# A change to a kernel

A Trainium2 kernel in raw Bass. Each change is traced through the code before it is run; then its result is given, and at the end why.

## The inputs

From the reference program:

~~~python
D_MODEL = 1024
BATCH = 1
SEQ = 256
DEPTH = 1
EPS = 1e-6
ROPE_THETA = 500000.0
ROPE_FRACTION = 4
ROT_HEAD_DIM = 64
ROPE_DIM = ROT_HEAD_DIM // ROPE_FRACTION
Q_BLOCK = 128
MAX_POS_OFFSET = 2048
DA_HEADS = 4
DA_QK_DIM = 64
DA_V_DIM = 2 * DA_QK_DIM
DA_WIDTH = DA_HEADS * DA_V_DIM
DS_HEADS = 8
DS_KV_HEADS = 2
DS_HEAD_DIM = 64
DS_WIDTH = DS_HEADS * DS_HEAD_DIM
IDX_HEADS = 8
IDX_DIM = 64
TOPK_MAX = 256
MEM_TOKENS = 256
MEM_HEADS = 4
MEM_HEAD_DIM = 128
MEM_WIDTH = MEM_HEADS * MEM_HEAD_DIM
PEER_HEADS = 8
PEER_N_KEYS = 128
PEER_N_EXPERTS = PEER_N_KEYS * PEER_N_KEYS
PEER_QUERY_DIM = 128
PEER_HALF = PEER_QUERY_DIM // 2
PEER_TOPK = 16
PEER_CHUNK = 128
DA_Q_COLS = DA_HEADS * 2 * DA_QK_DIM
DA_K_COLS = DA_HEADS * 2 * DA_QK_DIM
DA_V_COLS = DA_WIDTH
DS_Q_COLS = DS_WIDTH
DS_K_COLS = DS_KV_HEADS * DS_HEAD_DIM
DS_V_COLS = DS_KV_HEADS * DS_HEAD_DIM
IX_Q_COLS = IDX_HEADS * IDX_DIM
IX_K_COLS = IDX_DIM
IX_W_COLS = IDX_HEADS
GATE_COLS = 2 * D_MODEL
def setup_inputs(seed=0):
    out = dict(first_inputs(seed))
    for name, value in second_inputs(seed + 1).items():
        if name != "x":
            out[name + "_2"] = value
    return out
def setup_inputs(seed=0):
    import zlib
    import numpy as np
    out = dict(_drawn_inputs(seed))
    spreads = {}
    factors = {'da_subln_g': 3.205,
     'gate_bias': 5.436,
     'norm_mem_g': 8.0,
     'mem_kv_norm_g': 6.952,
     'norm_ffn_g': 2.803,
     'ffn_conv_b_2': 8.0,
     'ple_gate_norm_2': 5.828,
     'rw_a0_2': 4.268,
     'rw_k_k_2': 3.586,
     'rw_k_a_2': 2.727,
     'rw_ln_w_2': 3.106,
     'rw_ln_b_2': 8.0,
     'mla_q_norm_2': 8.0,
     'mla_kv_norm_2': 4.988}
    for name, (base, spread) in spreads.items():
        noise = np.random.default_rng([zlib.crc32(name.encode()), seed]).standard_normal(out[name].shape)
        drawn = base * np.exp(spread * noise) if base else spread * noise
        out[name] = __import__('jax').numpy.asarray(drawn.astype(out[name].dtype))
    for name, factor in factors.items():
        out[name] = (out[name] * factor).astype(out[name].dtype)
    return out
~~~

## The kernel

This version passes the check below. Parts that the changes do not touch are left out, as marked.

~~~python
import math
from contextlib import ExitStack, contextmanager
import numpy as np
import concourse.bass as bass
from concourse import mybir
F32 = mybir.dt.float32
I32 = mybir.dt.int32
U32 = mybir.dt.uint32
F32R = mybir.dt.float32r
BF16 = mybir.dt.bfloat16
ALU = mybir.AluOpType
ACT = mybir.ActivationFunctionType
AX = mybir.AxisListType.X
P = 128
T = 256
TT = T // P
D = 1024
DC = D // P
# ... lines 19 to 23 left out
RING = 4
# ... lines 25 to 28 left out
POSITIONS_AT = 65 * T
# ... lines 30 to 32 left out
L = 64
# ... lines 34 to 51 left out
PARAM_AT = {}
# ... lines 53 to 59 left out
CONST_AT = {c: i for i, c in enumerate(CONSTS)}
# ... lines 61 to 90 left out
N_GROUPS = _g
# ... lines 92 to 95 left out
        self.make, self.made, self.base, self.total = make, None, 0, 0
    @property
    def sem(self):
        self.made = self.made or self.make()
        return self.made
    def up(self, by=1):
        self.total += by
        return self.sem
    def at(self, n):
        return self.base + n
class Normed:
    def __init__(self, source, gain, chunks=DC, size=D, ready=(), keys=()):
        self.source, self.gain, self.chunks, self.size = source, gain, chunks, size
        self.ready, self.keys = ready, keys
# ... lines 110 to 115 left out
        self.place, self.rows = place, rows
# ... lines 117 to 120 left out
        self.source, self.sem, self.value, self.keys = source, sem, value, ()
# ... lines 122 to 125 left out
        self.source, self.ready, self.keys = source, ready, keys
# ... lines 127 to 131 left out
        self.ready, self.join, self.clear = ready, join, clear
class Times:
    def __init__(self, place, factor, first, onto=None):
        self.place, self.factor, self.first, self.onto = place, factor, first, onto
class Applied:
    def __init__(self, place, by, gain, to):
        self.place, self.by, self.gain, self.to = place, by, gain, to
# ... lines 139 to 143 left out
        self.at, self.until, self.banks, self.late = None, None, (), 0
# ... lines 145 to 164 left out
        self.place, self.tiles, self.rot = place, tiles, rot
# ... lines 166 to 170 left out
        self.place, self.gate, self.conv, self.taps, self.bias = place, gate, conv, taps, bias
class Unit:
    def __init__(self, mode, at, slot, place, chunks, tile, count, block, source):
        self.mode, self.at, self.slot, self.place, self.chunks = mode, at, slot, place, chunks
        self.tile, self.count, self.block, self.source = tile, count, block, source
        self.end = (block + chunks * count) // HALF
class Kernel:
    def __init__(self, nc, ctx, dram, out):
# ... lines 179 to 182 left out
        self.hn = sb("hn", [P, DC, T])
# ... lines 184 to 191 left out
        self.bank = [ctx.enter_context(nc.psum_tensor(f"bank{i}", [P, 512], F32)) for i in range(8)]
# ... lines 193 to 195 left out
        self.used = ctx.enter_context(nc.semaphore("weights_used"))
        self.sent = 0
        self.split = 0
        self.taken = 0
# ... lines 200 to 203 left out
        self.fetched = Counter(
            lambda: ctx.enter_context(nc.semaphore("fetched")))
# ... lines 206 to 222 left out
    def counter(self, name):
        if name not in self.counters:
            self.counters[name] = Counter(
                lambda: self.ctx.enter_context(self.nc.semaphore(name)))
        s = self.counters[name]
        s.base = s.total
        return s
    def chain(self, eng, name):
        if name not in self.chains:
            self.chains[name] = Counter(
                lambda: self.ctx.enter_context(self.nc.semaphore(f"{name}_chain")))
        c = self.chains[name]
        def link(ins):
            ins.then_inc(c.up(), 1)
            eng.wait_ge(c.sem, c.total)
        return link
    def param(self, name, chunk=0):
        at = PARAM_AT[name] + chunk
        return self.params[:, at:at + 1]
    def const(self, name):
        return self.consts[:, CONST_AT[name], :]
    def at(self, first, chunks, width=T):
        return self.arena[:, first:first + chunks * width].rearrange("p (c t) -> p c t", c=chunks)
# ... lines 246 to 255 left out
    def send(self, sp, g, at, source, it=0, turn=0):
# ... lines 257 to 269 left out
        to = self.ring[:, at, :].rearrange("p (k m f) -> p k m f", k=k, f=P)
# ... lines 271 to 275 left out
        lo = (q - tile) * k if chunks == DC else 0
# ... lines 277 to 282 left out
        end = min(split // 2 + RING, N_GROUPS)
# ... lines 284 to 304 left out
        at = slice((n % HALF) * P, (n % HALF + 1) * P)
# ... lines 306 to 310 left out
        at = slice((n % HALF) * P, (n % HALF + count) * P)
# ... lines 312 to 314 left out
        self.nc.tensor.matmul(to, lh, rh, start=start, stop=False, **more)
        self.nc.tensor.matmul(to, lh, rl, start=False, stop=False, **more)
        return self.nc.tensor.matmul(to, ll, rh, start=False, stop=stop, **more)
# ... lines 318 to 352 left out
        taken = self.taken
        for name, mode, source, place in jobs:
# ... lines 355 to 365 left out
        self.taken = taken
# ... lines 367 to 385 left out
        squared = [self.hn if s is not also else self.at(0, DC) for s, _, _ in norms]
# ... lines 387 to 389 left out
        summed = [self.bank[6 if s is also or i and beside is not None else 7][:, 0:T]
                  for i, (s, _, _) in enumerate(norms)]
# ... lines 392 to 413 left out
        rows = sorted({normed(u) for u, unit in enumerate(units)
                       if unit.mode == "tm" and normed(u) is not None})
# ... lines 416 to 429 left out
        def end(u, h):
            unit = units[u]
            tiles = unit.count if unit.mode == "tm" else min(unit.count, 2 * h + 2)
            return -(-(unit.block + unit.chunks * tiles) // HALF)
# ... lines 434 to 478 left out
        for source, at, chunks, start, _, slot in sources:
# ... lines 480 to 488 left out
        for i, (_, start, u) in enumerate(norms):
# ... lines 490 to 680 left out
                            nc.tensor.matmul(self.bank[6][:, 0:T], self.const("ones"),
                                             norm.squares[:, c, :], start=c == 0,
                                             stop=c == left - 1)
                        for c in range(left):
                            ins = nc.tensor.matmul(summed[i], self.const("ones"),
                                                   squared[i][:, c, :], start=c == 0,
                                                   stop=c == left - 1)
                        ins.then_inc(sums.up(), 1)
        state = {"kept": False, "inputs": 0, "folds": 0, "act": None, "dve": None}
# ... lines 690 to 926 left out
        bank = [b[:, :].rearrange("p (c t) -> p c t", c=2) for b in banks]
        gate, conv = gated.gate[:, u % 2, :, :], gated.conv[:, u % 2, :, :]
        each = inverse.unsqueeze(1).broadcast_to([P, 2, T])
# ... lines 930 to 950 left out
        source, to = half
# ... lines 952 to 954 left out
    def norm(self, source, gain, to, chunks=DC, size=D, eps=EPS, tokens=T):
# ... lines 956 to 975 left out
                    nc.tensor.matmul(ps, self.const("ones"), sq[:, c % 2, 0:tokens], start=c == 0,
                                     stop=c == chunks - 1).then_inc(sums.up(), 1)
# ... lines 978 to 990 left out
        tables = self.at(at, 2)
        self.sin, self.cos = tables[:, 0, :], tables[:, 1, :]
        loaded, gains, first_landed, soon_landed, kept = (
            self.counter(s) for s in ("loaded", "gains_landed", "ones_landed", "soon_landed",
                                     "positions_kept"))
        got, spread, angles, sines, dots, weights, exps = (
            self.counter(s) for s in ("positions_float", "positions_spread", "angles", "sines_made",
                                     "short_sums", "values_spread", "exps_made"))
# ... lines 999 to 1013 left out
        ones = CONST_AT["ones"]
# ... lines 1015 to 1034 left out
            nc.tensor.matmul(self.bank[7][:, 0:T], self.consts[0:1, CONST_AT["ones"], :], row,
                             start=True, stop=True).then_inc(spread.up(), 1)
            pe.wait_ge(dots.sem, dots.at(1))
            nc.tensor.matmul(self.bank[6][:, 0:2], self.consts[0:1, CONST_AT["ones"], :],
                             dot[:, 0:2], start=True, stop=True).then_inc(weights.up(), 1)
# ... lines 1040 to 1100 left out
        loaded, got, spread, kept, folded, angles = (
            self.counter(s) for s in ("positions_loaded", "positions_float", "positions_spread",
                                     "positions_kept", "angles_folded", "angles"))
# ... lines 1104 to 1110 left out
        def spread_positions(pe, bank):
            pe.wait_ge(got.sem, got.at(1))
            nc.tensor.matmul(bank, self.consts[0:1, CONST_AT["ones"], :], row, start=True, stop=True)\
                .then_inc(spread.up(), 1)
# ... lines 1115 to 1149 left out
    def attention_steps(self, tag, groups, work, kept, stat, places, fill=None, lam=None):
        nc = self.nc
        scored, scaled, expd, turned, held, mixed, normed, faced, done = (
            self.counter(f"{tag}_{s}") for s in ("dense_scored", "scaled", "dense_expd", "dense_probs_turned",
                                                 "probs_kept", "dense_mixed_values", "heads_normed",
                                                 "heads_turned", "ds_attention_out"))
# ... lines 1156 to 1185 left out
            def mix(f):
                _, _, keys, _, _, values, bank, col = flat[f]
                pe.wait_ge(held.sem, held.at(f + 1))
                if f in starts and starts.index(f) >= apart:
                    pe.wait_ge(normed.sem, normed.at(starts.index(f) - apart + 1))
                dv = values[0].shape[1]
                for j in range(keys // P):
                    ins = nc.tensor.matmul(self.bank[bank][:, col:col + dv],
                                           pt[f % 2][:, j * P:(j + 1) * P], values[j],
                                           start=j == 0, stop=j == keys // P - 1)
                ins.then_inc(mixed.up(), 1)
# ... lines 1197 to 1484 left out
    def memory(self, kmem, vm, *segments):
        x = self.x
        q, out = self.at(12 * T, 4), self.at(16 * T, 4)
        work = self.at(24 * T, 8)
# ... lines 1489 to 1507 left out
    def peer_scores(self):
        nc = self.nc
        x, hn = self.x, self.hn
# ... lines 1511 to 1514 left out
        scored = self.counter("dense_scored")
# ... lines 1516 to 1539 left out
    def expert_scores(self, sc, at):
        nc = self.nc
        hn = self.hn
# ... lines 1543 to 1545 left out
        shifted, expd, weighed, spun = (self.counter(s) for s in
                                        ("shifted", "dense_expd", "weights_made", "dense_probs_turned"))
        side, turned, number, one, less = self.choice_views()
# ... lines 1549 to 1557 left out
        with nc.Block(no_gpsimd_drain=True) as block:
# ... lines 1559 to 1622 left out
            def _(dve):
# ... lines 1624 to 1628 left out
                made = self.choose_experts(dve, sc, at, chosen)
# ... lines 1630 to 1655 left out
    def choose_experts(self, dve, sc, at, chosen):
# ... lines 1657 to 1664 left out
        made = [0]
# ... lines 1666 to 1668 left out
        def best(four, some, of):
# ... lines 1670 to 1675 left out
            for rest in (0, 8):
                part = slice(rest, rest + 8)
# ... lines 1678 to 1743 left out
    def expert_weights(self, hot):
        nc = self.nc
        turned, number, one, less = self.choice_views()[1:]
# ... lines 1747 to 1752 left out
        each = step * batch
# ... lines 1754 to 1756 left out
        with nc.Block(no_gpsimd_drain=True) as block:
            @block.scalar
            def _(act):
                def subtract(it, b):
# ... lines 1761 to 1792 left out
            def _(dve):
# ... lines 1794 to 1811 left out
                def merge(it, b):
                    dve.wait_ge(crossed.sem, it * step + crossed.at(b + 1))
                    part = scores[:, :, bass.ds(it * each + b * batch, batch)]
# ... lines 1815 to 1877 left out
    def expert_sum(self, s_high, s_low):
# ... lines 1879 to 1887 left out
        with nc.Block(no_gpsimd_drain=True) as block:
# ... lines 1889 to 1936 left out
            def _(dve):
# ... lines 1938 to 1955 left out
                for b in range(DC // 2):
                    part = self.x[:, 2 * b:2 * b + 2, :]
# ... lines 1958 to 1984 left out
    def mla(self, segments):
        nc = self.nc
        x, hn = self.x, self.hn
# ... lines 1988 to 1990 left out
        work = self.at(54 * T, 8)
# ... lines 1992 to 2000 left out
        turned = Roped(lambda n, c: q[:, n:n + c, :], 16, self.const("rot_2"), scaled[:, 0, :],
# ... lines 2002 to 2021 left out
    def key_rope_steps(self, one, keys, cos, sin, part, bank):
# ... lines 2023 to 2045 left out
        def act_steps(act):
            for i in range(count):
                if i in (2, 4):
                    act.wait_ge(roped.sem, roped.at(1))
                    some = keys[64:96, 4 * i - 8:4 * i - 4, :]
# ... lines 2051 to 2054 left out
    def hybrid(self):
        nc = self.nc
        x, hn = self.x, self.hn
        free = [0]
        def place(chunks, width=T):
            at = free[0]
            free[0] += chunks * width
            assert free[0] <= HYBRID_ROOM - 2 * T
            return self.at(at, chunks, width)
        out, rw = place(8), place(15)
# ... lines 2065 to 2073 stand in the diff
        mixing = self.mixing_steps(rw, mixed, keep, bent)
        mixing.at, mixing.until, mixing.banks = "hyb_fm", "lora", (0, 1, 2, 3, 4, 5)
        self.products([("hyb_rw", "fm", h, lambda n, c: rw[:, n:n + c, :]),
                       ("hyb_fm", "fm", h, lambda n, c: qk[:, n:n + c, :]),
                       ("hyb_v", "tm", h, lambda h, n, c: v[:, h, n * P:(n + c) * P]),
                       ("lora", "fm", Held(mixed[:, 12:13, :], bent.sem, bent.at(1)),
                        lambda n, c: lora[:, n:n + c, :]),
# ... lines 2081 to 2096 stand in the diff
        ready, faded, done = (self.counter(s) for s in ("output_ready", "tokens_faded", "tokens_mixed"))
        order = [12, 13, 14] + list(range(12))
# ... lines 2099 to 2103 left out
        def act_steps(act):
            for i in range(count):
                if i == 0:
                    act.wait_ge(ready.sem, ready.at(1))
# ... lines 2108 to 2119 left out
        def dve_steps(dve):
            for i in range(count):
                if i == 0:
                    nc.vector.tensor_scalar(keep[:, 0:15], mu, -1.0, 1.0, ALU.mult, ALU.add)\
                        .then_inc(ready.up(), 1)
                if 0 <= i - 1 < len(order):
                    c = order[i - 1]
                    dve.wait_ge(faded.sem, faded.at(i))
                    nc.vector.scalar_tensor_tensor(
                        out=mixed[:, c, 1:T], in0=rw[:, c, 0:T - 1], scalar=mu[:, c:c + 1],
# ... lines 2130 to 2136 stand in the diff
        H = 8
        C = math.exp(-0.5)
        r_, k_, v_ = mixed[:, 0:4, :], mixed[:, 4:8, :], mixed[:, 8:12, :]
        sw, a = lora[:, 0:4, :], lora[:, 4:8, :]
        cum, kk, reset, grow = spare[:, 0:4, :], spare[:, 4:8, :], spare[:, 8, :], spare[:, 9:13, :]
# ... lines 2142 to 2155 stand in the diff
                def score(h):
                    r, c = 64 * (h % 2), h // 2
                    if h >= 4:
                        pe.wait_ge(soft.sem, soft.at(h - 3))
# ... lines 2160 to 2164 left out
                    nc.tensor.matmul(bank[:, P:T], k[r:r + 64, c, 0:P], q[r:r + 64, c, P:T],
                                     start=True, stop=True)
# ... lines 2167 to 2197 stand in the diff
                self.token_sums(pe, bt, 7).then_inc(ready.up(), 1)
                for t in range(TT):
# ... lines 2200 to 2203 left out
                    ins.then_inc(turned.up(), 1)
                for h in range(4, H):
                    score(h)
                pe.wait_ge(rooted.sem, rooted.at(1))
# ... lines 2208 to 2223 stand in the diff
                    nc.scalar.activation(sw[:, c, :], sw[:, c, :], ACT.Sigmoid,
                                         bias=self.param("rw_w0_2", c)).then_inc(opened.up(), 1)
                for c in range(4):
                    nc.scalar.activation(a[:, c, :], a[:, c, :], ACT.Sigmoid,
                                         bias=self.param("rw_a0_2", c)).then_inc(opened.up(), 1)
                for h in range(H):
                    act.wait_ge(scored.sem, scored.at(h + 1))
                    bank = self.bank[h % 4][:, 0:W]
                    nc.scalar.activation(z_(h), bank, ACT.Copy, scale=64 ** -0.5).then_inc(zs.up(), 1)
                    nc.scalar.activation(l_(h), bank, ACT.Abs, scale=64 ** -0.5).then_inc(soft.up(), 1)
                    if h == 3:
                        act.wait_ge(turned.sem, turned.at(1))
                        nc.scalar.activation(v_tm[:, 0, :], self.bank[5][:, :], ACT.Copy)\
                            .then_inc(kept_act.up(), 1)
                        act.wait_ge(shrunk.sem, shrunk.at(1))
                        self.wide_root(size, by_head).then_inc(rooted.up(), 1)
                        act.wait_ge(decay.sem, decay.at(1))
                        nc.scalar.activation(grow, cum, ACT.Exp, scale=C)
                        nc.scalar.activation(at, at, ACT.Exp, scale=-C).then_inc(decays.up(), 1)
                act.wait_ge(spread.sem, spread.at(1))
                nc.scalar.activation(rt, cum, ACT.Exp, scale=-C).then_inc(decays.up(), 1)
# ... lines 2245 to 2272 stand in the diff
                nc.vector.scalar_tensor_tensor(out=centre, in0=self.const("head_ones"),
                                               scalar=-1.0 / 64, in1=self.const("ident"),
                                               op0=ALU.mult, op1=ALU.add)
                dve.wait_ge(raised.sem, raised.at(4))
                nc.vector.tensor_tensor(bt, kk, kk, ALU.mult).then_inc(squared.up(), 1)
                link(nc.vector.memset(reset, 1.0))
                link(nc.vector.memset(reset.rearrange("p (n l) -> p n l", l=L)[:, :, 0:1], 0.0))
                dve.wait_ge(opened.sem, opened.at(4))
                for c in range(4):
# ... lines 2282 to 2284 left out
                    ins.then_inc(raised.up(), 1)
# ... lines 2286 to 2303 left out
                ins.then_inc(squared.up(), 1)
                dve.wait_ge(spread.sem, spread.at(1))
                for s, bank in self.banks(5):
                    ins = nc.vector.tensor_tensor(kk[:, s, :], kk[:, s, :], bank, ALU.mult)
                ins.then_inc(used.up(), 1)
                dve.wait_ge(used.sem, used.at(1))
                link(nc.vector.tensor_tensor(bt, kk, a, ALU.mult))
                dve.wait_ge(decays.sem, decays.at(1))
                link(nc.vector.tensor_tensor(bt, bt, grow, ALU.mult))
                link(nc.vector.tensor_tensor(kt, k_, grow, ALU.mult))
                link(nc.vector.scalar_tensor_tensor(
# ... lines 2315 to 2335 stand in the diff
        return flat.rearrange("p (h d) -> p h d", d=64), flat.rearrange("p (t f) -> p t f", t=TT)
    def token_sums(self, pe, source, bank):
# ... lines 2338 to 2345 left out
    def over_heads(self, pe, values, bank):
        for c in range(4):
            for t in range(TT):
                each = values[:, t, c * P:(c + 1) * P]
# ... lines 2350 to 2357 left out
        return ins
    def banks(self, bank):
# ... lines 2360 to 2366 stand in the diff
        y = A2.rearrange("p m i -> p (m i)").rearrange("p (t f) -> p t f", t=TT)
        squares = B2.rearrange("p m i -> p (m i)").rearrange("p (t f) -> p t f", t=TT)
        ups, incl, low, up, _, off, one = range(7)
        rows = [slice(64 * j, 64 * j + 64) for j in range(2)]
        def of(m, b):
            return m[:, 4 * b:4 * b + 4, :]
# ... lines 2373 to 2379 stand in the diff
                    ins = nc.tensor.matmul(bank(b, second)[r, c, :], lhs[r, 4 * b + c, :],
                                           rhs[r, 4 * b + c, :], start=True, stop=True)
# ... lines 2382 to 2475 left out
        load, spread_positions, bank_free, table_steps, turn = self.table_steps(
            1, self.tables, out[:, 0:2, :], out[0:1, 2, :], out[0:1, 3, :].bitcast(I32))
        made, kept, seconds, turned, stood = (
            self.counter(s) for s in ("products_made", "products_kept", "scores_kept", "turned",
                                     "turned_kept"))
        turns = {2: [(0, 0), (0, 1), (1, 0), (1, 1)], 4: [(2, 0), (2, 1)]}
        sources = at, bt, kt
# ... lines 2483 to 2490 stand in the diff
        def quarter(number, lo):
            return self.bank[number][:, lo:lo + T].rearrange("p (c i) -> p c i", c=4)
        by_act = [n for n, step in enumerate(steps) if step[2] is not None]
        def seconds_by(n, b):
            return 4 * by_act.index(n) + b + 1
# ... lines 2496 to 2505 stand in the diff
                        if n - 1 in by_act:
                            pe.wait_ge(seconds.sem, seconds.at(seconds_by(n - 1, latest)))
                        if n == 3 and b == 0:
                            pe.wait_ge(stood.sem, stood.at(4))
                        if n == 8 and b == 0:
                            pe.wait_ge(stood.sem, stood.at(6))
                            bank_free(pe)
# ... lines 2513 to 2527 stand in the diff
                        for p in range(2):
# ... lines 2529 to 2535 stand in the diff
                                                           start=False, stop=True)
                    for n in chunks:
                        last[n].then_inc(held.up(), 1)
                def within(t):
# ... lines 2540 to 2546 stand in the diff
                    ins.then_inc(inside.up(), 1)
                def move(n):
                    for c in range(4):
                        for r in rows:
                            ins = nc.tensor.matmul(quarter(7, T * (n - 1))[r, c, :], C[r, 4 * n + c, :],
                                                   state[n - 1][r, c, :], start=True, stop=True)
                    ins.then_inc(chained.up(), 1)
# ... lines 2554 to 2565 stand in the diff
                hold((2,))
# ... lines 2567 to 2574 left out
                read(3)
# ... lines 2576 to 2582 stand in the diff
            def _(sp):
                load(sp)
            @block.scalar
            def _(act):
# ... lines 2587 to 2602 stand in the diff
                                                 scale=self.param("rw_ln_w_2", c))\
                                .then_inc(scaled.up(), 1)
                    if n == 12:
                        turn(act)
# ... lines 2607 to 2613 stand in the diff
                    nc.scalar.activation(squares[:, t, :], y[:, t, :], ACT.Square)\
                        .then_inc(squared.up(), 1)
                    act.wait_ge(sized.sem, sized.at(t + 1))
                    some_sizes = size[:, 8 * t:8 * t + 8]
                    nc.scalar.activation(some_sizes, some_sizes, ACT.Sqrt).then_inc(rooted.up(), 1)
            @block.vector
# ... lines 2620 to 2630 stand in the diff
                            half = slice(n - 3, n - 1)
# ... lines 2632 to 2636 left out
                def end(n):
                    each = ends[:, :, 0].rearrange("p (c n) -> p c n", c=4)[:, :, n:n + 1]
                    return each.broadcast_to([P, 4, 64])
# ... lines 2640 to 2646 stand in the diff
                    return m[:, t, :].rearrange("p (h i) -> p h i", i=64)
                def measure(t):
                    each = size[:, 8 * t:8 * t + 8]
                    dve.wait_ge(squared.sem, squared.at(t + 1))
                    link(nc.vector.tensor_reduce(each, by_head(squares, t), AX, ALU.add))
                    link(nc.vector.tensor_scalar(each, each, 1.0 / 64, GN_EPS, ALU.mult, ALU.add))
                    nc.vector.reciprocal(each, each).then_inc(sized.up(), 1)
                def norm(t):
                    dve.wait_ge(rooted.sem, rooted.at(t + 1))
                    each = size[:, 8 * t:8 * t + 8].unsqueeze(2).broadcast_to([P, 8, 64])
                    nc.vector.tensor_tensor(by_head(y, t), by_head(y, t), each, ALU.mult)\
                        .then_inc(normed.up(), 1)
# ... lines 2659 to 2674 stand in the diff
                        join(0, rows[1])
                    dve.wait_ge(chained.sem, chained.at(n))
                    link(nc.vector.tensor_tensor(some, some, quarter(7, T * (n - 1)), ALU.add))
                    nc.vector.tensor_tensor(state[n], some, end(n), ALU.mult).then_inc(moved.up(), 1)
# ... lines 2679 to 2688 left out
    def last_norm(self, before, name):
        nc = self.nc
        x, hn = self.x, self.hn
        squares, sums, mean, root, gained, ready, stored = (
# ... lines 2693 to 2765 left out
def _constants():
# ... lines 2767 to 2775 left out
    made = {
# ... lines 2777 to 2860 left out
~~~

## The check

Each version is built for the chip and then run in the instruction-level simulator with its race detector on. The run must end, and the outputs must be finite and agree with the reference within bounds. A version can fail by a data race, a semaphore race, a deadlock, NaN or inf, wrong values, a read of memory that it has not written, or a refusal by the build. The simulator fills memory that was never written with NaN and refuses most reads of bytes that still belong to an earlier tile.

## Change 1, to the kernel above

~~~diff
--- before.py
+++ after.py
@@ -2065,9 +2065,10 @@
         gate, bonus, rt = place(4), place(4), place(4)
         at, bt, kt, ends = place(4), place(4), place(4), place(16, 4)
         v_tm, folded, centre = place(TT, 512), place(7, L), place(1, P)
+        v, work = place(TT, 512), place(16, 3 * P)
         start = free[0]
         mixed, keep, lora = place(15), place(1, 16)[:, 0, :], place(8)
-        qk, v, work = place(8), place(TT, 512), place(16, 3 * P)
+        qk = place(8)
         h = Twice(x, "final_norm_g", "attn_norm_2.0",
                   work.rearrange("p a b -> p (a b)")[:, 0:8 * T].rearrange("p (c t) -> p c t", t=T))
         bent = self.counter("lora_inputs_bent")
@@ -2081,16 +2082,17 @@
                        ("lora_g", "fm", Held(mixed[:, 13:15, :], bent.sem, bent.at(2)),
                         lambda n, c: gate[:, n:n + c, :])],
                       whole=x, beside=mixing)
-        self.branches(qk[:, 0:4, :], qk[:, 4:8, :], v, out[:, 0:4, :], work, mixed, lora, bonus, rt, at,
+        self.branches(qk[:, 0:4, :], qk[:, 4:8, :], work, mixed, lora, bonus, rt, at,
                       bt, kt, ends, v_tm, rw, folded, centre[:, 0, :])
         free[0] = start
-        tm = [place(TT, 512) for _ in range(3)] + [v_tm]
+        tm = [self.at(8 * T + n * TT * 512, TT, 512) for n in range(3)] + [v_tm]
         inverse, qb, qk_ = place(16, L), place(16, L), place(16, L)
         tnv, ta, gain = place(TT, 512), place(16, L), place(4)
         size = place(1, 16)[:, 0, :]
-        slots = [place(16, L) for _ in range(5)]
+        slots = [place(16, L) for _ in range(3)]
+        slots += [hn[:, n:n + 4, :].rearrange("p c (m i) -> p (c m) i", i=L) for n in (0, 4)]
         self.recurrence(at, bt, kt, rt, tm, inverse, qb, qk_, tnv, ta, slots, folded, bonus, gate, gain,
-                        ends, size, out[:, 4:8, :])
+                        ends, size, v, work, out[:, 0:4, :], out[:, 4:8, :])
         return out
     def mixing_steps(self, rw, mixed, keep, bent):
         nc = self.nc
@@ -2130,7 +2132,7 @@
                         in1=mixed[:, c, 1:T], op0=ALU.mult, op1=ALU.add).then_inc(done.up(), 1)
                 yield
         return Steps(count, pe_steps, act_steps, dve_steps)
-    def branches(self, q, k, v, out, work, mixed, lora, bonus, rt, at, bt, kt, ends, v_tm, spare,
+    def branches(self, q, k, work, mixed, lora, bonus, rt, at, bt, kt, ends, v_tm, spare,
                  folded, centre):
         nc = self.nc
         W = 3 * P
@@ -2142,14 +2144,12 @@
         size = spare[:, 13, 0:16]
         by_head, by_token = self.spread_views(rt)
         z_, l_ = (lambda h: work[:, h, :]), (lambda h: work[:, 8 + h, :])
-        names = ("dense_scored", "scores_kept", "softplus_parts", "exps_made", "parts_scaled", "bent_parts",
-                 "sums_made", "shifted", "dense_expd", "dense_mixed_values", "ds_attention_out", "gates_open",
+        names = ("dense_scored", "scores_kept", "softplus_parts", "exps_made", "gates_open",
                  "weights_made", "squares_ready", "square_sums_ready", "mean_ready", "root_ready",
-                 "values_spread", "sizes_used", "short_sums", "choice_made", "turned", "turned_act",
-                 "turned_dve")
-        (scored, zs, soft, eased, logged, logs, summed, argued, expd, mixes, taken, opened, raised,
-         squared, ready, shrunk, rooted, spread, used, decay, decays, turned, kept_act, kept_dve) = (
-            self.counter(s) for s in names)
+                 "values_spread", "sizes_used", "short_sums", "turned", "turned_act", "turned_dve")
+        (scored, zs, soft, eased, opened, raised, squared, ready, shrunk, rooted, spread, used, decay,
+         turned, kept_act, kept_dve) = (self.counter(s) for s in names)
+        decays = self.counter("choice_made")
         with nc.Block(no_gpsimd_drain=True) as block:
             @block.tensor
             def _(pe):
@@ -2167,31 +2167,6 @@
                     nc.tensor.matmul(bank[:, T:W], keep, own, start=True, stop=False)
                     nc.tensor.matmul(bank[:, T:W], k[r:r + 64, c, P:T], q[r:r + 64, c, P:T],
                                      start=False, stop=True).then_inc(scored.up(), 1)
-                def suffix(h):
-                    pe.wait_ge(logs.sem, logs.at(h + 1))
-                    if h < 4:
-                        pe.wait_ge(soft.sem, soft.at(h + 5))
-                    else:
-                        pe.wait_ge(argued.sem, argued.at(h - 3))
-                    bank, l = self.bank[h % 4], l_(h)
-                    suf = self.const("suffix")
-                    nc.tensor.matmul(bank[:, 0:P], suf, l[:, 0:P], start=True, stop=True)
-                    nc.tensor.matmul(bank[:, P:T], suf, l[:, P:T], start=True, stop=False)
-                    nc.tensor.matmul(bank[:, P:T], self.const("ones"), l[:, T:W], start=False,
-                                     stop=True)
-                    nc.tensor.matmul(bank[:, T:W], suf, l[:, T:W], start=True, stop=True)\
-                        .then_inc(summed.up(), 1)
-                def mix(h):
-                    pe.wait_ge(expd.sem, expd.at(h + 1))
-                    if h % 2 == 0 and h >= 4:
-                        pe.wait_ge(taken.sem, taken.at(h // 2 - 1))
-                    r, w = 64 * (h % 2), z_(h)
-                    bank = self.bank[(4, 7)[h // 2 % 2]]
-                    vh = lambda j: v[:, j, 64 * h:64 * h + 64]
-                    nc.tensor.matmul(bank[r:r + 64, 0:P], vh(0), w[:, 0:P], start=True, stop=True)
-                    nc.tensor.matmul(bank[r:r + 64, P:T], vh(0), w[:, P:T], start=True, stop=False)
-                    nc.tensor.matmul(bank[r:r + 64, P:T], vh(1), w[:, T:W], start=False, stop=True)\
-                        .then_inc(mixes.up(), 1)
                 for h in range(4):
                     score(h)
                 pe.wait_ge(squared.sem, squared.at(1))
@@ -2208,16 +2183,9 @@
                 pe.wait_ge(kept_act.sem, kept_act.at(1))
                 pe.wait_ge(kept_dve.sem, kept_dve.at(1))
                 self.over_heads(pe, by_token, 5).then_inc(spread.up(), 1)
-                for h in range(4):
-                    suffix(h)
                 pe.wait_ge(squared.sem, squared.at(2))
                 pe.wait_ge(used.sem, used.at(1))
                 self.head_sums(pe, sw, 5).then_inc(ready.up(), 1)
-                for h in range(4, H):
-                    suffix(h)
-                pe.wait_ge(shrunk.sem, shrunk.at(1))
-                for h in range(H):
-                    mix(h)
             @block.scalar
             def _(act):
                 for c in range(4):
@@ -2245,28 +2213,13 @@
                 for h in range(H):
                     act.wait_ge(soft.sem, soft.at(h + 1))
                     nc.scalar.activation(l_(h), l_(h), ACT.Exp, scale=-1.0).then_inc(eased.up(), 1)
-                for h in range(H):
-                    act.wait_ge(eased.sem, eased.at(h + 1))
-                    nc.scalar.activation(l_(h), l_(h), ACT.Ln, bias=1.0).then_inc(logged.up(), 1)
                 for j in range(2):
                     r, own = slice(64 * j, 64 * j + 64), CONST_AT["up_strict"]
                     nc.scalar.activation(folded[r, 0:6, :], self.consts[r, own:own + 6, r], ACT.Copy)
                     nc.scalar.activation(folded[r, 6, :], self.const("ident")[r, r], ACT.Copy)
-                for h in range(H):
-                    act.wait_ge(argued.sem, argued.at(h + 1))
-                    nc.scalar.activation(z_(h), z_(h), ACT.Exp).then_inc(expd.up(), 1)
             @block.vector
             def _(dve):
                 link = self.chain(dve, "dve")
-                def softplus(h):
-                    dve.wait_ge(zs.sem, zs.at(h + 1))
-                    dve.wait_ge(logged.sem, logged.at(h + 1))
-                    nc.vector.scalar_tensor_tensor(out=l_(h), in0=z_(h), scalar=0.0, in1=l_(h),
-                                                   op0=ALU.max, op1=ALU.add).then_inc(logs.up(), 1)
-                def argue(h):
-                    dve.wait_ge(summed.sem, summed.at(h + 1))
-                    nc.vector.tensor_tensor(z_(h), z_(h), self.bank[h % 4][:, 0:W], ALU.subtract)\
-                        .then_inc(argued.up(), 1)
                 for c in range(4):
                     nc.vector.tensor_scalar(kk[:, c, :], k_[:, c, :], self.param("rw_k_k_2", c), None,
                                             ALU.mult).then_inc(raised.up(), 1)
@@ -2315,21 +2268,12 @@
                     out=at.rearrange("p c t -> p (c t)"), in0=kk.rearrange("p c t -> p (c t)"),
                     scalar=-1.0, in1=at.rearrange("p c t -> p (c t)"), op0=ALU.mult, op1=ALU.mult))
                 dve.wait_ge(decays.sem, decays.at(2))
-                nc.vector.tensor_copy(ends[:, :, 0].rearrange("p (c n) -> p c n", c=4),
-                                      rt.rearrange("p c (n l) -> p c n l", l=L)[:, :, :, L - 1])
-                for h in range(H + 2):
-                    if h < H:
-                        softplus(h)
-                    if h >= 2:
-                        argue(h - 2)
+                link(nc.vector.tensor_copy(ends[:, :, 0].rearrange("p (c n) -> p c n", c=4),
+                                           rt.rearrange("p c (n l) -> p c n l", l=L)[:, :, :, L - 1]))
                 link(nc.vector.tensor_tensor(rt, rt, r_, ALU.mult))
                 dve.wait_ge(ready.sem, ready.at(2))
                 for s, bank in self.banks(5):
                     nc.vector.tensor_tensor(bonus[:, s, :], bank, v_[:, s, :], ALU.mult)
-                for c in range(H // 2):
-                    dve.wait_ge(mixes.sem, mixes.at(2 * c + 2))
-                    nc.vector.tensor_copy(out[:, c, :], self.bank[(4, 7)[c % 2]][:, 0:T])\
-                        .then_inc(taken.up(), 1)
     @staticmethod
     def spread_views(chunks):
         flat = chunks.rearrange("p c t -> p (c t)")
@@ -2360,7 +2304,7 @@
         return [(slice(2 * b, 2 * b + 2),
                  self.bank[bank + b][:, :].rearrange("p (c t) -> p c t", c=2)) for b in range(2)]
     def recurrence(self, at, bt, kt, rt, tm, W, qb, qk, tnv, ta, slots, folded, bonus, gate, gain,
-                   ends, size, out):
+                   ends, size, v, work, dense, out):
         nc = self.nc
         A, B, C, A2, B2 = slots
         at_tm, b_tm, k_tm, v_tm = tm
@@ -2373,7 +2317,7 @@
         def masked(i):
             return folded[:, i, :].unsqueeze(1).broadcast_to([P, 4, L])
         def bank(b, second):
-            return self.bank[2 * b + second][:, 0:T].rearrange("p (c i) -> p c i", c=4)
+            return self.bank[b][:, second * T:second * T + T].rearrange("p (c i) -> p c i", c=4)
         def product(b, second, lhs, rhs):
             for c in range(4):
                 for r in rows:
@@ -2483,8 +2427,13 @@
         held, chained, moved, inside, inside_kept, outside, joined, squared, sized, rooted, normed, \
             scaled = (self.counter(s) for s in (
                 "sums_made", "state_read", "state_moved", "parts_turned", "outputs_kept",
-                "dense_mixed_values", "gained", "squares_ready", "mean_ready", "root_ready",
+                "output_ready", "gained", "squares_ready", "mean_ready", "root_ready",
                 "values_spread", "parts_scaled"))
+        logged, logs, summed, argued, expd, mixes, taken = (self.counter(s) for s in (
+            "softplus_parts", "bent_parts", "dense_scored", "shifted", "dense_expd",
+            "dense_mixed_values", "ds_attention_out"))
+        heads, wide = 8, 3 * P
+        z_, l_ = (lambda h: work[:, h, :]), (lambda h: work[:, 8 + h, :])
         done = len(steps)
         state = [A[:, 4 * n:4 * n + 4, :] for n in range(3)]
         some = A[:, 12:16, :]
@@ -2496,10 +2445,36 @@
         with nc.Block(no_gpsimd_drain=True) as block:
             @block.tensor
             def _(pe):
+                def suffix(h):
+                    pe.wait_ge(logs.sem, logs.at(h + 1))
+                    if h >= 2:
+                        pe.wait_ge(argued.sem, argued.at(h - 1))
+                    bank, l = self.bank[6 + h % 2], l_(h)
+                    suf = self.const("suffix")
+                    nc.tensor.matmul(bank[:, 0:P], suf, l[:, 0:P], start=True, stop=True)
+                    nc.tensor.matmul(bank[:, P:T], suf, l[:, P:T], start=True, stop=False)
+                    nc.tensor.matmul(bank[:, P:T], self.const("ones"), l[:, T:wide], start=False,
+                                     stop=True)
+                    nc.tensor.matmul(bank[:, T:wide], suf, l[:, T:wide], start=True, stop=True)\
+                        .then_inc(summed.up(), 1)
+                def mix(h):
+                    pe.wait_ge(expd.sem, expd.at(h + 1))
+                    if h % 2 == 0 and h >= 4:
+                        pe.wait_ge(taken.sem, taken.at(h // 2 - 1))
+                    r, w = slice(64 * (h % 2), 64 * (h % 2) + 64), z_(h)
+                    bank = self.bank[4 + h // 2 % 2]
+                    vh = lambda j: v[:, j, 64 * h:64 * h + 64]
+                    nc.tensor.matmul(bank[r, 0:P], vh(0), w[:, 0:P], start=True, stop=True)
+                    nc.tensor.matmul(bank[r, P:T], vh(0), w[:, P:T], start=True, stop=False)
+                    nc.tensor.matmul(bank[r, P:T], vh(1), w[:, T:wide], start=False, stop=True).then_inc(mixes.up(), 1)
                 for n, (make, _, _) in enumerate(steps):
                     for b in range(4):
                         if n in pairs and b % 2:
                             continue
+                        if b == 2 and 0 <= n - 3 < heads:
+                            suffix(n - 3)
+                        if b == 2 and 0 <= n - 6 < heads:
+                            mix(n - 6)
                         latest = b + (1 if n in pairs else 0)
                         if n:
                             pe.wait_ge(kept.sem, kept.at(4 * (n - 1) + latest + 1))
@@ -2513,15 +2488,14 @@
                         for ins in make(b) if n in pairs else [make(b)]:
                             ins.then_inc(made.up(), 1)
                     for j, (i, t) in enumerate(turns.get(n, [])):
-                        if n - 1 in by_act:
-                            pe.wait_ge(seconds.sem, seconds.at(seconds_by(n - 1, j)))
                         for c in range(4):
                             ins = nc.tensor.transpose(
-                                self.bank[2 * j + 1][:, c * P:(c + 1) * P],
+                                self.bank[4 + j][:, c * P:(c + 1) * P],
                                 sources[i][:, c, t * P:(t + 1) * P], self.const("ident"))
                         ins.then_inc(turned.up(), 1)
                     if n == 5:
-                        spread_positions(pe, self.bank[7][:, 0:T])
+                        pe.wait_ge(stood.sem, stood.at(6))
+                        spread_positions(pe, self.bank[5][:, 0:T])
                 def hold(chunks):
                     last = {}
                     for c in range(4):
@@ -2529,7 +2503,7 @@
                             for n in chunks:
                                 t, r = n // 2, rows[n % 2]
                                 each = slice(64 * (2 * c + p), 64 * (2 * c + p) + 64)
-                                to = quarter(1 + 2 * n, 0)[rows[p], c, :]
+                                to = quarter(4 + n, 0)[rows[p], c, :]
                                 nc.tensor.matmul(to, b_tm[r, t, each], tnv[r, t, each], start=True,
                                                  stop=False)
                                 last[n] = nc.tensor.matmul(to, k_tm[r, t, each], v_tm[r, t, each],
@@ -2540,7 +2514,7 @@
                     for h in range(8):
                         each, m = slice(64 * h, 64 * h + 64), 4 * (2 * t + h % 2) + h // 2
                         for r in rows:
-                            to = self.bank[4 * t][r, each]
+                            to = self.bank[t][r, each]
                             nc.tensor.matmul(to, qb[r, m, :], tnv[r, t, each], start=True, stop=False)
                             ins = nc.tensor.matmul(to, qk[r, m, :], v_tm[r, t, each], start=False,
                                                    stop=True)
@@ -2554,12 +2528,13 @@
                 def read(n):
                     for c in range(4):
                         for p in range(2):
-                            ins = nc.tensor.matmul(quarter(2 + 4 * p, T * (n // 2))[rows[n % 2], c, :],
+                            ins = nc.tensor.matmul(quarter(2 + p, T * (n // 2))[rows[n % 2], c, :],
                                                    rt[rows[p], c, L * n:L * n + L],
                                                    state[n - 1][rows[p], c, :], start=True, stop=True)
                     ins.then_inc(outside.up(), 1)
                 pe.wait_ge(kept.sem, kept.at(4 * (done - 1) + 2))
                 pe.wait_ge(seconds.sem, seconds.at(seconds_by(by_act[-1], 3)))
+                pe.wait_ge(taken.sem, taken.at(heads // 2))
                 hold((0, 1))
                 within(0)
                 pe.wait_ge(kept.sem, kept.at(4 * (done - 1) + 4))
@@ -2576,7 +2551,7 @@
                 for t in range(TT):
                     pe.wait_ge(normed.sem, normed.at(t + 1))
                     for c in range(4):
-                        ins = nc.tensor.transpose(self.bank[1 + 2 * t][:, c * P:(c + 1) * P],
+                        ins = nc.tensor.transpose(self.bank[4 + t][:, c * P:(c + 1) * P],
                                                   y[:, t, c * P:(c + 1) * P], self.const("ident"))
                     ins.then_inc(turned.up(), 1)
             @block.sync
@@ -2587,16 +2562,26 @@
                 for c in range(4):
                     nc.scalar.activation(bonus[:, c, :], bonus[:, c, :], ACT.Identity,
                                          bias=self.param("rw_ln_b_2", c)).then_inc(scaled.up(), 1)
+                for h in range(heads):
+                    nc.scalar.activation(l_(h), l_(h), ACT.Ln, bias=1.0).then_inc(logged.up(), 1)
                 stands = 0
                 for n, (_, _, second) in enumerate(steps):
                     for b in range(4) if second is not None else ():
-                        act.wait_ge(made.sem, made.at(4 * n + b + 1))
+                        act.wait_ge(kept.sem, kept.at(4 * n + b + 1))
                         second(b).then_inc(seconds.up(), 1)
                     for j, (i, t) in enumerate(turns.get(n, [])):
                         stands += 1
                         act.wait_ge(turned.sem, turned.at(stands))
-                        nc.scalar.activation(tm[i][:, t, :], self.bank[2 * j + 1][:, :], ACT.Copy)\
+                        nc.scalar.activation(tm[i][:, t, :], self.bank[4 + j][:, :], ACT.Copy)\
                             .then_inc(stood.up(), 1)
+                    if 0 <= n - 4 < heads:
+                        act.wait_ge(argued.sem, argued.at(n - 4 + 1))
+                        nc.scalar.activation(z_(n - 4), z_(n - 4), ACT.Exp).then_inc(expd.up(), 1)
+                    if n in (8, 10, 12, 14):
+                        c = n // 2 - 4
+                        act.wait_ge(mixes.sem, mixes.at(2 * c + 2))
+                        nc.scalar.activation(dense[:, c, :], self.bank[4 + c % 2][:, 0:T],
+                                             ACT.Copy).then_inc(taken.up(), 1)
                     if n == 4:
                         for c in range(4):
                             nc.scalar.activation(gain[:, c, :], gate[:, c, :], ACT.Copy,
@@ -2607,7 +2592,7 @@
                         nc.scalar.activation(self.small[:, T:T + 1], self.const("ones")[:, 0:1], ACT.Sqrt)
                 for t in range(TT):
                     act.wait_ge(inside.sem, inside.at(t + 1))
-                    nc.scalar.activation(y[:, t, :], self.bank[4 * t][:, :], ACT.Copy)\
+                    nc.scalar.activation(y[:, t, :], self.bank[t][:, :], ACT.Copy)\
                         .then_inc(inside_kept.up(), 1)
                 for t in range(TT):
                     act.wait_ge(joined.sem, joined.at(t + 1))
@@ -2620,11 +2605,22 @@
             def _(dve):
                 self.dve_wait = dve.wait_ge
                 link = self.chain(dve, "dve")
-                tables = table_steps(dve, self.bank[7][:, 0:T])
+                tables = table_steps(dve, self.bank[5][:, 0:T])
                 for n, (_, take, _) in enumerate(steps):
                     for b in range(4):
                         dve.wait_ge(made.sem, made.at(4 * n + b + 1))
                         take(b).then_inc(kept.up(), 1)
+                        if b == 0 and 0 <= n - 1 < heads:
+                            h = n - 1
+                            dve.wait_ge(logged.sem, logged.at(h + 1))
+                            nc.vector.scalar_tensor_tensor(out=l_(h), in0=z_(h), scalar=0.0, in1=l_(h),
+                                                           op0=ALU.max, op1=ALU.add)\
+                                .then_inc(logs.up(), 1)
+                        if b == 2 and 0 <= n - 4 < heads:
+                            h = n - 4
+                            dve.wait_ge(summed.sem, summed.at(h + 1))
+                            nc.vector.tensor_tensor(z_(h), z_(h), self.bank[6 + h % 2][:, 0:wide],
+                                                    ALU.subtract).then_inc(argued.up(), 1)
                         if n == 4 and b == 3 or n >= 6 and b % 2:
                             next(tables, None)
                         if n in (3, 5) and b == 3:
@@ -2640,7 +2636,7 @@
                 def join(t, r):
                     for p in range(2):
                         part = y[r, t, :].rearrange("p (c q i) -> p c q i", q=2, i=64)[:, :, p, :]
-                        ins = nc.vector.tensor_tensor(part, part, quarter(2 + 4 * p, T * t)[r, :, :],
+                        ins = nc.vector.tensor_tensor(part, part, quarter(2 + p, T * t)[r, :, :],
                                                       ALU.add)
                     ins.then_inc(joined.up(), 1)
                 def by_head(m, t):
@@ -2659,16 +2655,16 @@
                 def leave(t):
                     now = slice(t * P, t * P + P)
                     dve.wait_ge(turned.sem, turned.at(6 + t + 1))
-                    faces = self.bank[1 + 2 * t][:, :].rearrange("p (c t) -> p c t", c=4)
+                    faces = self.bank[4 + t][:, :].rearrange("p (c t) -> p c t", c=4)
                     link(nc.vector.tensor_tensor(out[:, :, now], faces, gain[:, :, now], ALU.mult))
                     nc.vector.tensor_tensor(out[:, :, now], out[:, :, now], bonus[:, :, now], ALU.add)
                 dve.wait_ge(held.sem, held.at(1))
-                nc.vector.tensor_tensor(state[0], quarter(1, 0), end(0), ALU.mult)\
+                nc.vector.tensor_tensor(state[0], quarter(4, 0), end(0), ALU.mult)\
                     .then_inc(moved.up(), 1)
                 for n in (1, 2):
                     dve.wait_ge(moved.sem, moved.at(n))
                     dve.wait_ge(held.sem, held.at(n + 1))
-                    link(nc.vector.tensor_tensor(some, state[n - 1], quarter(1 + 2 * n, 0), ALU.add))
+                    link(nc.vector.tensor_tensor(some, state[n - 1], quarter(4 + n, 0), ALU.add))
                     if n == 2:
                         dve.wait_ge(outside.sem, outside.at(1))
                         dve.wait_ge(inside_kept.sem, inside_kept.at(1))
~~~

### Trace

1. Inventory, in diff order.
- `hybrid`: `v` and `work` move before `start`; `tm[0..2]` go to arena 8T onward; two slots go to `hn`; the call arguments change.
- `branches`: `v` and `out` dropped, semaphore names rezipped, `suffix`, `mix`, Ln, `softplus`, `argue`, final Exp and `out` copies removed; the `ends` copy gets `link`.
- `recurrence`: products move to bank b, halves 0:256 and 256:512. Seven counters are added and `outside` is renamed.
- PE: `suffix` on banks 6/7, `mix` on banks 4/5, turns on 4+j, positions on 5, `hold` on 4+n, `within` on t, `read` on 2+p, final transposes on 4+t.
- ACT: Ln, Exp and `dense` copies added; seconds wait on `kept`.
- DVE: softplus and argue added, bank numbers changed.

2. Space, in words per partition. Before `start`: out 2048, rw 3840, gate/bonus/rt 3072, at/bt/kt 3072, ends 64, v_tm 1024, folded 448, centre 128, totalling 13696. The new v and work add 1024+6144, giving 20864. First phase: 3840+16+2048+2048 = 7952, ending at 28816, as before. Second phase: inverse/qb/qk_ 3072, tnv/ta/gain 3072, size 16, slots 3072 = 9232, ending at 30096. The old second phase ended at 28048, so the peak grows by 1280 words. The assert against `HYBRID_ROOM - 2 * T` has its constant left out; no refusal is shown.

3. Do the relocated tiles overlap live data? `tm` spans 2048..5119, inside rw at 2048..5887. rw is `spare` in `branches` (kk, cum, reset, grow), and `recurrence` does not receive it. Each `hn` slot has 4*256 = 1024 = 16*64 elements, and strides 256 and 64 merge to `(c m)`. hn feeds products before `branches`; no printed recurrence line reads it as hn. Dense goes to out chunks 0..3, while table scratch and `leave` use chunks 4..7. work and v lie below the reset `start`, so z, l and v survive. Closed.

4. `branches` names: 16 strings for 16 variables, plus `decays` from "choice_made". In order, scored takes dense_scored, opened gates_open, raised weights_made, decay short_sums, kept_dve turned_dve. Call and definition both have 15 arguments. PE `score(h)` for h>=4 still waits `soft.at(h-3)`. The head_sums into bank 5 still waits `used`. The `ends` copy is linked before `rt` is overwritten. Printed users of removed names are all gone.

5. Can ACT and DVE meet in one product bank now that the halves share it? DVE waits `made.at(4n+b+1)`, takes, and increments kept. ACT waits `kept.at(4 * n + b + 1)` before `second(b)`. For n=1, b=0 that is kept 5. PE at n=2 rewrites bank 0 only after kept 5 and that second. For pairs, `latest` is b+1 and covers both banks. PSUM forbids two engines in one bank and quadrant at once, the Trainium skill's PSUM page states; these waits separate them.

6. Does start=True in one half damage the other? Only has_written bits clear, not data (same page), and `product` runs single start/stop matmuls. No accumulation across halves is printed. `suffix` and `mix` keep each accumulating pair adjacent.

7. Turns at n=2 use banks 4..7. `suffix(0)` enters bank 6 at n=3, b=2, after n=3, b=0 waited `stood.at(4)`. Turns at n=4 use 4 and 5, covered by the same wait. Positions enter bank 5 at n=5 after `stood.at(6)`. `mix(0)` enters bank 4 at n=6, also after stood 6. `mix(2)` enters bank 5 at n=8, b=2, after `bank_free(pe)` at b=0. All are ordered.

8. Head pipeline, h=0: logged 1 up front, logs 1 at DVE n=1, suffix at PE n=3, argued 1 at DVE n=4, expd 1 at ACT n=4, mix at PE n=6. Middle, h=4: suffix at n=7 waits argued 3 (DVE n=6); mix at n=10 waits taken 1 (ACT n=8, itself on mixes 2 from PE n=7). Last, h=7: logs 8 at n=8, suffix n=10 waits argued 6 (n=9), argued 8 at n=11, expd 8 at n=11, mix at n=13. taken 4 at ACT n=14 waits mixes 8. The z rewrite in argue follows softplus through logs and summed. No backward wait appears.

9. Could the tables generator close a cycle? Its first call is at DVE n=4, b=3, after kept 20. If it waits for positions, PE must finish n=5: kept up to 20, logs 3 (DVE n=3), argued 1 (DVE n=4, b=2), stood 6 (ACT n=4), and got 1, which `spread_positions` waits for. Each but got 1 is earlier than that call. ACT stood 6 comes before its Exp wait. Likely closed; where got is raised is left out. The bodies of the takes, which may use `self.dve_wait`, are left out.

10. Does the loop reach n=14? `len(steps)` is left out; the printed `if n == 12` shows only intent for 12. PE later needs `taken.at(heads // 2)` = 4, so a list shorter than 15 would hang. Nothing printed shows that it is shorter.

11. Tail banks. `hold((0, 1))` writes 4 and 5 after taken 4. `hold((2,))` writes 6 and `move` writes 7; argued 7 and 8 were reached through expd 7 and 8. `within` writes banks 0 and 1 after kept +2 for t=0 and the last seconds. `read` uses 2 and 3 at columns 0 (n=1) or 256 (n=2, 3). While DVE joins rows 64..127 of columns 0:256, `read(2)` writes partitions 0..63, other quadrants. `read(3)` needs state[2], made after that join. Final transposes into 4 and 5 follow `normed`, later than the DVE hold reads, and `leave` reads the same banks. Closed.

12. Counters in `recurrence`: "dense_mixed_values" now serves mixes and `outside` takes "output_ready", so no name is shared inside the block. Reuse across blocks starts from `base = total`. dense is written for c = 0..3, replacing the removed DVE copies.

13. Weighing: no fault follows from the printed lines. The riskiest access is `mix(2)` into bank 5 where positions lay, closed by `bank_free(pe)` at n=8; next is the shared product bank, closed by `act.wait_ge(kept.sem, ...)`. Residual risk sits in the room constant, the step count and the take bodies. The forecast is a pass.

Verdict before the run: it passes the check (chance of passing: 75 in 100).

### Result

The version passed the check. It also gave the right result on a Trainium2 chip.

## Why change 1 passed

A near version failed with a data race:

~~~text
PsumBankConflict: PSUM bank conflict (core 0): DVE READ(bank0) and the earlier Activation READ(bank0) both use PSUM bank 0, partitions 0-31, and nothing orders them: the earlier instruction is Activation instruction #1525 and engine DVE is only synchronized with Activation instructions through #1512.
Prior Instruction I-10388 : ACT Activation wait:S[products_made]>=69 out=[dt.float32@hn_set+1024:[[2048, 128], [1, 256]]] in=[dt.float32@bank0_set+256:[[512, 128], [1, 256]], 0, 1, 0] func=ActivationFunctionType.Copy  update:S[scores_kept]++1
[cut]
~~~

From that version to this one:

~~~diff
--- before.py
+++ after.py
@@ -2463,11 +2463,9 @@
                         pe.wait_ge(taken.sem, taken.at(h // 2 - 1))
                     r, w = slice(64 * (h % 2), 64 * (h % 2) + 64), z_(h)
-                    lo = h // 2 % 2 * T
+                    bank = self.bank[4 + h // 2 % 2]
                     vh = lambda j: v[:, j, 64 * h:64 * h + 64]
-                    nc.tensor.matmul(self.bank[4][r, lo:lo + P], vh(0), w[:, 0:P], start=True, stop=True)
-                    nc.tensor.matmul(self.bank[4][r, lo + P:lo + T], vh(0), w[:, P:T], start=True,
-                                     stop=False)
-                    nc.tensor.matmul(self.bank[4][r, lo + P:lo + T], vh(1), w[:, T:wide], start=False,
-                                     stop=True).then_inc(mixes.up(), 1)
+                    nc.tensor.matmul(bank[r, 0:P], vh(0), w[:, 0:P], start=True, stop=True)
+                    nc.tensor.matmul(bank[r, P:T], vh(0), w[:, P:T], start=True, stop=False)
+                    nc.tensor.matmul(bank[r, P:T], vh(1), w[:, T:wide], start=False, stop=True).then_inc(mixes.up(), 1)
                 for n, (make, _, _) in enumerate(steps):
                     for b in range(4):
@@ -2570,5 +2568,5 @@
                 for n, (_, _, second) in enumerate(steps):
                     for b in range(4) if second is not None else ():
-                        act.wait_ge(made.sem, made.at(4 * n + b + 1))
+                        act.wait_ge(kept.sem, kept.at(4 * n + b + 1))
                         second(b).then_inc(seconds.up(), 1)
                     for j, (i, t) in enumerate(turns.get(n, [])):
@@ -2583,5 +2581,5 @@
                         c = n // 2 - 4
                         act.wait_ge(mixes.sem, mixes.at(2 * c + 2))
-                        nc.scalar.activation(dense[:, c, :], self.bank[4][:, c % 2 * T:c % 2 * T + T],
+                        nc.scalar.activation(dense[:, c, :], self.bank[4 + c % 2][:, 0:T],
                                              ACT.Copy).then_inc(taken.up(), 1)
                     if n == 4:
~~~

The riskiest place is the product layout. `self.bank[b][:, second * T:second * T + T]` puts both halves of a product in one bank; the old `self.bank[2 * b + second]` gave each half its own bank, so ACT and DVE could both start on `made`.

Now DVE's `take(b)` and ACT's `second(b)` read the same bank. `act.wait_ge(kept.sem, kept.at(4 * n + b + 1))` starts ACT only after the take has finished. PE's waits on `kept` and `seconds` hold back the next write, so DVE's next take is ordered after that second too.

The near version kept `made` there. Its message shows ACT I-10388, waiting `S[products_made]>=69`, reading `bank0_set+256`, the second half of bank 0, against an unordered DVE read of bank 0. That DVE read is likely the take of the same product; the cut message does not name it.

The deciding rule is in the message and in the Trainium skill's PSUM page: two engines may not access one bank and quadrant at once, reads against reads included.

The near version's `mix` and `dense` lines also shared bank 4: `mix(3)` has no `taken` wait while ACT may copy the other half. By the code `mix(3)` against that copy is a second conflict, in bank 4, which the printed part of the message does not report; separate banks 4 and 5 remove it.

The trace in hindsight. Step 5 decided it: it quotes the `kept` wait and closes the same bank and quadrant hazard that the near version's run exposed. Step 13 ranks that access second, behind `mix(2)` on bank 5.



Steps 2, 9 and 10 rest on left-out lines: the room constant, the take and table bodies, and the length of `steps`. Step 5's example also assumes that step 1 has a second. The pass and the right chip result settle the room, the absence of a hang and a list long enough to reach `taken` 4.

To carry over. When a change packs two PSUM tiles with different reading engines into one bank, check that the readers wait on each other, since a shared wait on the producer leaves their reads unordered.
